# A change to a kernel

A Trainium2 kernel in raw Bass. Each change is traced through the code before it is run; then its result is given, and at the end why.

## The inputs

From the reference program:

~~~python
D_MODEL = 1024
BATCH = 1
SEQ = 256
DEPTH = 2
N_MIXERS = 3
N_HEADS = 8
HEAD_DIM = D_MODEL // N_HEADS
ROT_DIM = HEAD_DIM // 4
ROPE_THETA = 500000.0
MOBA_BLOCK = 256
MOBA_TOPK = 3
Q_CHUNK = 16
POOL_WINDOWS = (2, 4, 8, 16)
N_POOL_GROUPS = len(POOL_WINDOWS)
POOL_GROUP_DIM = D_MODEL // N_POOL_GROUPS
CONV_WIDTH = 3
D_FF = 4 * D_MODEL
NORM_EPS = 1e-6
NEG_INF = -1e30
CHUNK = 64
N_A_LAYERS = DEPTH // 2
N_B_LAYERS = DEPTH - N_A_LAYERS
MLA_HEADS = 8
Q_LORA = 384
KV_LORA = 256
NOPE_DIM = 128
ROPE_DIM = 64
V_DIM = 128
ROPE_THETA_2 = 10000.0
Q_BLOCK = 128
B_HEADS = 16
B_HEAD_DIM = 64
LEFT_CHUNKS = 8
BAND = (LEFT_CHUNKS + 1) * CHUNK
MAX_REL = 256
REL_TABLE = MAX_REL + CHUNK
D_FF_2 = -(-8 * D_MODEL // (3 * 256)) * 256
EPS = 1e-6
_drawn_inputs = setup_inputs
def setup_inputs(seed=0):
    out = dict(first_inputs(seed))
    for name, value in second_inputs(seed + 1).items():
        if name != "x":
            out[name + "_2"] = value
    return out
def setup_inputs(seed=0):
    import zlib
    import numpy as np
    out = dict(_drawn_inputs(seed))
    spreads = {}
    factors = {'norm_mix': 4.478, 'mla_g_q_2': 4.225, 'b_rel_table_2': 3.767}
    for name, (base, spread) in spreads.items():
        noise = np.random.default_rng([zlib.crc32(name.encode()), seed]).standard_normal(out[name].shape)
        drawn = base * np.exp(spread * noise) if base else spread * noise
        out[name] = __import__('jax').numpy.asarray(drawn.astype(out[name].dtype))
    for name, factor in factors.items():
        out[name] = (out[name] * factor).astype(out[name].dtype)
    return out
~~~

## The kernel

This version passes the check below. Parts that the changes do not touch are left out, as marked.

~~~python
from contextlib import ExitStack
import concourse.bass as bass
from concourse import mybir
F32 = mybir.dt.float32
F32R = mybir.dt.float32r
I32 = mybir.dt.int32
ALU = mybir.AluOpType
ACT = mybir.ActivationFunctionType
P = 128
T = 256
TT = T // P
D = 1024
# ... lines 13 to 17 left out
HALF = 512
# ... lines 19 to 29 left out
H1, HD1, ROT1 = 8, 128, 16
QL, KVL, ROT2 = 384, 256, 32
REL = 320
C_IDENT = 0
C_INV = C_IDENT + P
C_CAUSAL = C_INV + ROT1 + ROT2
C_CHUNKED = C_CAUSAL + T
# ... lines 37 to 61 left out
    at = {}
# ... lines 63 to 79 left out
AT = plan()
# ... lines 81 to 83 left out
def place():
    ffn = {AT["ffn0"] + m for m in range(2, 3 * NF)} | {AT["ffn1"] + m for m in range(2, 3 * NF)}
    slot, prev, nth = [], [], []
# ... lines 87 to 106 left out
def two_blocks(nc, a, out):
    with ExitStack() as ctx:
# ... lines 109 to 140 left out
        qk_tok = arena[:, 0:4096].rearrange("p (t n) -> p t n", t=TT)
# ... lines 142 to 154 left out
        V = xs
        V2 = arena[:, 2048:4096].rearrange("p (t n) -> p t n", t=TT)
        ident = const[:, C_IDENT:C_IDENT + P]
        causal = const[:, C_CAUSAL:C_CAUSAL + T]
        chunked = const[:, C_CHUNKED:C_CHUNKED + T]
        inv = const[:, C_INV:C_INV + NA]
        ps = ctx.enter_context(nc.psum_tensor("ps", [P, 8 * HALF], F32))
        def bank(b, lo=0, hi=HALF):
            return ps[:, b * HALF + lo:b * HALF + hi]
        w_loaded = [sem(f"w_loaded{s}") for s in range(SLOTS)]
        hi_ready = sem("hi_ready")
        lo_ready = sem("lo_ready")
        w_used = sem("w_used")
# ... lines 168 to 171 left out
        first_half_lo = sem("first_half_lo")
# ... lines 173 to 198 left out
        qkv_a = sem("qkv_copied_act")
        qkv_v = sem("qkv_copied_dve")
        roped = sem("roped")
        heads_turned = sem("heads_turned")
        heads_copied = sem("heads_copied")
# ... lines 204 to 241 left out
        moba = Attn("moba", 8, 128.0 ** -0.5, 0)
        mla = Attn("mla", 8, 192.0 ** -0.5, 16)
        chk = Attn("chk", 16, 64.0 ** -0.5, 32)
        XR = {"mix0": 0, "mlp0": 1, "mix1": 2, "mlp1": 3, "final": 4, "pre0": 5, "fpre0": 6,
              "kvsrc": 7, "pre1": 7, "fpre1": 8}
        TURN = {"mix0": 0, "mlp0": 1, "mlp1": 2, "pre0": 3, "lora": 4, "fpre0": 5, "kvsrc": 6,
                "pre1": 7, "fpre1": 8}
        XSR = {"mix0": 0, "mlp0": 1, "mix1": 2, "mlp1": 3, "pre0": 4, "lora": 5, "fpre0": 6,
               "kvsrc": 7, "pre1": 8, "fpre1": 9}
        ACTN = {"mix0": 0, "mlp0": 1, "mix1": 2, "mlp1": 3, "pre0": 4, "lora": 5, "fpre0": 6,
                "kvsrc": 7, "pre1": 8, "fpre1": 9}
        ACC = {"wo": 0, "mlp0": 1, "mlp1": 2, "mwo": 3, "ffn0": 4, "bwo": 5, "ffn1": 6}
        BY_QUARTERS = ("mlp0", "mix1", "mlp1", "final", "pre0")
# ... lines 255 to 258 left out
        def quarter(name, p):
            h, t = (p % 2, p // 2) if name in BY_TILES else (p // 2, p % 2)
            return h, t, slice(h * HALF, (h + 1) * HALF)
        def act_quarter(acts, name, p):
            h, t, _ = quarter(name, p)
            return acts[:, 4 * h:4 * h + 4, t * P:(t + 1) * P]
        def by_token(ap):
# ... lines 266 to 271 stand in the diff
        w_gate2 = a["ffn_w_gate_2"].rearrange("l (k p) (n f) -> l n p k f", p=P, f=FC)
        w_up2 = a["ffn_w_up_2"].rearrange("l (k p) (n f) -> l n p k f", p=P, f=FC)
        w_down2 = a["ffn_w_down_2"].rearrange("l (n k p) f -> l n p k f", p=P, k=2)
        def two_rows(w):
# ... lines 276 to 282 stand in the diff
                return a["pool_w"][0].rearrange("g (k p) f -> p (g k) f", p=P)
            if kind == "wa":
                return two_rows(a["mla_w_a_2"][0])[i]
            if kind == "uqr":
# ... lines 287 to 291 left out
            if kind == "mwo":
# ... lines 293 to 295 left out
            if kind == "kvv":
                return a["w_kv_shared_2"].rearrange("(h k p) (n f) -> h n p k f", h=2, p=P, f=HALF)[i % 2, 2 + i // 2]
# ... lines 298 to 303 left out
        row_source = {
            "mix0": a["norm_mix"][0:1, :], "mlp0": a["norm_mlp"][0:1, :], "mix1": a["norm_mix"][1:2, :],
            "pool_scale": a["pool_scale"][0:1, :], "mlp1": a["norm_mlp"][1:2, :],
            "final": a["norm_final"].rearrange("(a n) -> a n", a=1),
# ... lines 308 to 326 left out
        def _(sp):
            def load(c, s, src, width, freed):
                if freed is not None:
                    sp.wait_ge(lo_ready, freed)
                sp.dma_start(raw[:, s, 0:width].rearrange("p (k f) -> p k f", f=src.shape[-1]), src)\
                  .then_inc(w_loaded[s], 16)
            def load_one(c):
                kind, i, width = CHUNKS[c]
                if kind in ("uq", "uqr"):
                    s, n = SLOT[c], QL // P
                    sp.wait_ge(lo_ready, PREV[c] + 1)
                    src = source(kind, i)
                    dst = raw[:, s, 0:width].rearrange("p (k h d) -> p k h d", k=n, d=src.shape[-1])
                    for k in range(n):
                        sp.dma_start(dst[:, k], src[:, k]).then_inc(w_loaded[s], 16)
# ... lines 342 to 355 left out
            for layer in range(2):
# ... lines 357 to 359 left out
                with sp.Fori(0, (NM - 2) // 2) as i:
                    for j in range(4):
                        c = n0 + 3 + j
                        src = w_up1[layer, i * 2 + 2 + j // 2] if j % 2 == 0 else w_down1[layer, i * 2 + 1 + j // 2]
                        sp.wait_ge(lo_ready, i * 4 + (c - 3))
# ... lines 365 to 371 left out
            for layer in range(2):
# ... lines 373 to 375 left out
                with sp.Fori(1, NF - 1) as i:
                    for j, src in enumerate((w_down2[layer, i - 1], w_gate2[layer, i + 1], w_up2[layer, i + 1])):
                        c = n0 + 4 + j
                        sp.wait_ge(lo_ready, i * 3 + (c - 3 + 1 - 3))
# ... lines 380 to 386 left out
            for t in range(TT):
                for h in range(2):
                    sp.wait_ge(x_ready, 4 * 9 + 2 * t + h + 1)
                    cols = slice(h * HALF, (h + 1) * HALF)
                    sp.dma_start(out[0, t * P:(t + 1) * P, cols], x[:, t, cols]).then_inc(out_stored, 16)
# ... lines 392 to 399 left out
        def norm_stat(name, t, what, lo=0, hi=1):
            n = 2 * NORM[name]
            return stat[:, what, n:n + 2, 0] if t is BOTH else stat[:, what, n + t, lo:hi]
# ... lines 403 to 453 left out
        def post_stats(act, sum_squares, root, name, done, acc):
            act.wait_ge(acc_part, 3 * acc + 2)
            sum_squares(name, 0, ps[:, 0:D], D)
            root(name, 0)
# ... lines 458 to 470 stand in the diff
                .then_inc(qrT_copied, 1)
        @block.scalar
        def _(act):
            cursor = [0]
            tables = [0]
            def preload(func):
                n = tables[0]
                tables[0] += 1
                nc.scalar.activation(table[:, n:n + 1], ident[:, 0:1], func)
            def hi_part(s, width, loaded, freed):
                act.wait_ge(w_loaded[s], loaded)
                if freed is not None:
                    act.wait_ge(w_used, freed)
                nc.scalar.activation(whi[:, s, 0:width], raw[:, s, 0:width], ACT.Copy).then_inc(hi_ready, 1)
            def hi_before(c):
                while cursor[0] < NCH and PREV[cursor[0]] < c:
                    hi_next()
            half_done = [0]
            def hi_half():
                q = cursor[0]
                s, n = SLOT[q], half_done[0]
                if n == 0:
                    act.wait_ge(w_loaded[s], 16 * NTH[q])
                    act.wait_ge(w_used, PREV[q] + 1)
                ins = nc.scalar.activation(whi[:, s, n * D:(n + 1) * D], raw[:, s, n * D:(n + 1) * D], ACT.Copy)
# ... lines 496 to 506 left out
            def sum_squares(name, t, src, width, col=0):
                nc.scalar.activation(junk[:, col * HALF:col * HALF + width], src, ACT.Square,
                                     accum_out=norm_stat(name, t, 0, col, col + 1)).then_inc(squares, 1)
            def root(name, t, width=1):
                count = 2 if t is BOTH else 1
                act.wait_ge(var_ready, 2 * NORM[name] + (2 if t is BOTH else t + 1))
# ... lines 513 to 521 left out
            def copy_turned(name, parts=range(4)):
                for p in parts:
                    act.wait_ge(turned, 4 * TURN[name] + p + 1)
                    nc.scalar.activation(act_quarter(act_hi, name, p), bank(4 + p).rearrange("p (k t) -> p k t", t=P),
                                         ACT.Copy).then_inc(act_hi_ready, 1)
            def exponentials(at, h, buffer):
                act.wait_ge(at.maxed, h + 1)
                for t in range(TT):
                    lo, hi = (0, P) if t == 0 else (P, 3 * P)
                    c = at.col + 2 * h + t
                    nc.scalar.activation(probs[:, buffer, lo:hi], probs[:, buffer, lo:hi], ACT.Exp,
                                         bias=soft[:, 1, c:c + 1], scale=at.scale,
                                         accum_out=soft[:, 2, c:c + 1])\
                        .then_inc(at.exped, 1)
            def copy_probs(at, g):
                act.wait_ge(at.p_turned, g + 1)
                nc.scalar.activation(probsT[:, g % 2, :], bank(6, 0, 3 * P), ACT.Copy)\
                    .then_inc(at.p_copied, 1)
# ... lines 540 to 547 stand in the diff
                    g = h - 3
                    if 0 <= g < at.heads:
                        copy_out(at, g)
                    if h < at.heads:
                        exponentials(at, h, h % 3)
                    if h == at.heads - 1:
                        preload(ACT.Sqrt)
                    if due(cursor[0], w_o, h):
                        hi_next()
# ... lines 557 to 566 left out
            def mlp_layer(f, layer):
                n0 = f.first
                def head(i, first):
                    act.wait_ge(w_used, n0 + 1 if first else i * 2 + n0)
# ... lines 571 to 573 left out
                def tail(i, first, last=False):
                    act.wait_ge(f.h_done, i + 1)
                    if not first and not last:
                        act.wait_ge(w_used, i * 2 + (n0 + 1))
# ... lines 578 to 596 left out
            def ffn_layer(f):
# ... lines 598 to 603 left out
                def tail(i, first, last=False):
                    act.wait_ge(f.h_done, i + 1)
                    if not first and not last:
                        act.wait_ge(w_used, i * 3 + (n0 + 2))
# ... lines 608 to 627 left out
                hi_before(n0 + 3 * (NF - 1) + 1)
            act.dma_start(rows[:, 0, :], row_source["mix0"].partition_broadcast(P)
                          .rearrange("q a n -> q (a n)")).then_inc(first_row_loaded, 16)
            copy_turned("mix0", (0, 1))
            for h, landed in enumerate((first_half_loaded, w_loaded[SLOT[0]])):
                act.wait_ge(landed, 16)
                nc.scalar.activation(whi[:, SLOT[0], h * D:(h + 1) * D], raw[:, SLOT[0], h * D:(h + 1) * D],
                                     ACT.Copy).then_inc(hi_ready if h else first_half_hi, 1)
            cursor[0] = 1
            copy_turned("mix0", (2, 3))
            hi_before(0)
            stats("mix0")
            act.wait_ge(angle_ready, 1)
            nc.scalar.activation(sin[:, :, :], red[:, :, :], ACT.Sin).then_inc(trig_ready, 1)
# ... lines 642 to 657 stand in the diff
            mlp_layer(mlp[0], 0)
            hi_before(mlp[0].first + 31)
            stats("mix1")
            for b in range(4):
                act.wait_ge(pooled, b + 1)
                nc.scalar.activation(act_hi[:, 2 * b:2 * b + 2, :].rearrange("p k t -> p (k t)"), bank(4 + b),
                                     ACT.Copy).then_inc(act_hi_ready, 1)
            hi_before(AT["pool"])
# ... lines 666 to 668 left out
            hi_before(mlp[1].first + 31)
            stats("final")
            copy_turned("pre0")
            stats("pre0")
            hi_before(AT["wa"])
            act.wait_ge(scale_ready, 4)
            act.wait_ge(acc_wa, 1)
            nc.scalar.activation(lora[:, 0, :], ps[:, HALF - 352:HALF + 352], ACT.Copy, scale=norm_stat("pre0", 0, 6)).then_inc(lora_a, 1)
            for t in range(TT):
# ... lines 678 to 681 left out
                if t == 0:
                    hi_before(AT["wa"] + 2)
            preload(ACT.Exp)
            for t in range(TT):
                act.wait_ge(turned, 4 * TURN["lora"] + t + 1)
                nc.scalar.activation(act_hi[:, 0:4, t * P:(t + 1) * P],
                                     bank(4 + t).rearrange("p (k t) -> p k t", t=P), ACT.Copy)\
                    .then_inc(act_hi_ready, 1)
            for t in range(TT):
                act.wait_ge(turned, 4 * TURN["lora"] + t + 3)
                nc.scalar.activation(act_hi[:, 4, t * P:(t + 1) * P], bank(6 + t, 0, P), ACT.Copy)\
                    .then_inc(act_hi_ready, 1)
                nc.scalar.activation(krT[:, t * P:(t + 1) * P], bank(6 + t, P, 2 * P), ACT.Copy)\
                    .then_inc(kr_copied, 1)
            for j in range(2):
                c = AT["uq"] + j
                hi_before(c)
                act.wait_ge(w_used, c + 1)
                for b in range(2):
                    h = 4 * j + 2 * b
                    nc.scalar.activation(qT[:, h:h + 2, :].rearrange("p h t -> p (h t)"), bank((0, 6)[j] + b),
                                         ACT.Copy).then_inc(qn_copied, 1)
            copy_qr(act, 0)
            copy_qr(act, 1)
            for j in range(2):
                c = AT["ukv"] + j
                hi_before(c)
                act.wait_ge(w_used, c + 1)
# ... lines 710 to 716 stand in the diff
            stats("fpre0")
            preload(ACT.Silu)
            ffn_layer(ffn[0])
            hi_before(ffn[0].first + 32)
# ... lines 721 to 725 left out
            for n in range(2):
                c = AT["kvv"] + 2 * n
                hi_before(c + 1)
                act.wait_ge(w_used, c + 2)
                nc.scalar.activation(V2[:, 0, n * HALF:(n + 1) * HALF], bank(2 * n), ACT.Copy,
                                     scale=norm_stat("kvsrc", 0, 6)).then_inc(vs_copied, 1)
            copy_turned("pre1")
            hi_before(AT["bq"] + 2)
            pair_step(chk, 0)
            hi_before(AT["bq"] + 3)
# ... lines 736 to 739 left out
            hi_before(AT["bwo"] + 3)
# ... lines 741 to 747 left out
        def _(dve):
# ... lines 749 to 754 left out
            def lo_part(s, width, value):
                dve.wait_ge(hi_ready, value)
                nc.vector.tensor_tensor(wlo[:, s, 0:width], raw[:, s, 0:width], whi[:, s, 0:width].bitcast(F32),
                                        ALU.subtract).then_inc(lo_ready, 1)
            def lo_before(c):
                while cursor[0] < NCH and PREV[cursor[0]] < c:
                    lo_next()
            half_done = [0]
            def lo_half():
# ... lines 764 to 766 left out
                cols = slice(n * D, (n + 1) * D)
# ... lines 768 to 770 left out
                if n:
                    ins.then_inc(lo_ready, 1)
# ... lines 773 to 780 left out
            def mean_square(name, t, widths=(D,), before=None):
                dve.wait_ge(squares, squares_after(name, 1 if t is BOTH else t))
# ... lines 783 to 786 left out
                ins.then_inc(var_ready, 2 if t is BOTH else 1)
            def inverse_root(name, t, widths=(D,), mean=True, before=None):
# ... lines 789 to 793 left out
                dve.wait_ge(root_ready, 2 * NORM[name] + (2 if t is BOTH else t + 1))
# ... lines 795 to 806 left out
            def norm(name):
                inverse_root(name, BOTH)
                wait_row(dve, name)
                for p in range(4):
                    h, t, cols = quarter(name, p)
                    scaled(xs[:, t, cols], x[:, t, cols], name, t, row(name)[:, cols]).then_inc(xs_ready, 1)
# ... lines 813 to 832 left out
            def gained(name, p):
                h, t, cols = quarter(name, p)
# ... lines 835 to 850 left out
            def residual(done, acc, scales=None, then=None):
                for p in range(4):
                    h, t, cols = quarter(then, p)
                    dve.wait_ge(*((acc_part, 3 * acc + p + 1) if p < 3 else (w_used, done)))
# ... lines 855 to 864 left out
            def post(name, before=None, then=None):
                wait_row(dve, name)
                for t in range(TT):
# ... lines 868 to 870 left out
                    for h in range(2):
                        cols = slice(h * HALF, (h + 1) * HALF)
                        nc.vector.scalar_tensor_tensor(out=x[:, t, cols], in0=xs[:, t, cols],
                                                       scalar=norm_stat(name, t, 6), in1=x[:, t, cols],
                                                       op0=ALU.mult, op1=ALU.add).then_inc(x_ready, 1)
# ... lines 876 to 878 left out
            def rope(src, dst, c, s, n, tmp):
                x1, x2 = src
                y1, y2 = dst
                nc.vector.tensor_tensor(tmp[0], x1, c, ALU.mult)
                nc.vector.tensor_tensor(tmp[1], x2, s, ALU.mult)
                nc.vector.tensor_tensor(tmp[2], x2, c, ALU.mult)
                link(nc.vector.tensor_tensor(tmp[3], x1, s, ALU.mult))
                nc.vector.tensor_tensor(y1, tmp[0], tmp[1], ALU.subtract)
                return nc.vector.tensor_tensor(y2, tmp[2], tmp[3], ALU.add)
            def maxima(at, h, mask, buffer, b):
                c = at.col + 2 * h
# ... lines 890 to 895 left out
                nc.vector.tensor_scalar(soft[:, 1, c:c + 2], soft[:, 0, c:c + 2], -at.scale, None,
                                        ALU.mult).then_inc(at.maxed, 1)
            def normalized(at, g, buffer):
                dve.wait_ge(at.exped, 2 * g + 2)
                c = at.col + 2 * g
                link(nc.vector.reciprocal(soft[:, 3, c:c + 2], soft[:, 2, c:c + 2]))
                for t in range(TT):
                    lo, hi = (0, P) if t == 0 else (P, 3 * P)
                    ins = nc.vector.tensor_scalar(probs[:, buffer, lo:hi], probs[:, buffer, lo:hi],
                                                  soft[:, 3, c + t:c + t + 1], None, ALU.mult)
                ins.then_inc(at.normed, 1)
            def split_out(at, k):
# ... lines 908 to 915 stand in the diff
                        maxima(at, h, mask, h % 3, 4 + h % 2)
                    g = h - 1
                    if 0 <= g < at.heads:
                        normalized(at, g, g % 3)
                    g = h - 3
                    if 0 <= g < at.heads:
                        split_out(at, g)
                    if h and due(cursor[0], w_o, h - 1):
                        lo_next()
            def pair_maxima(at, j, masks):
                for e in range(2):
                    mask = masks(2 * j + e)
# ... lines 928 to 938 left out
            def mlp_layer(f):
                n0 = f.first
                def square(i, first=False):
# ... lines 942 to 944 left out
                    nc.vector.tensor_tensor(hf, relu, relu, ALU.mult).then_inc(f.h_done, 1)
# ... lines 946 to 960 left out
            def ffn_layer(f, name):
                n0 = f.first
                def scale_gate(i, value, first=False):
                    dve.wait_ge(w_used, value)
# ... lines 965 to 968 left out
                def gated(i, value, first=False):
                    dve.wait_ge(f.act_done, i + 1)
                    dve.wait_ge(w_used, value)
                    if not first:
                        dve.wait_ge(f.lo_done, i)
                    nc.vector.tensor_tensor(hf, relu, bank(5), ALU.mult).then_inc(f.h_done, 1)
# ... lines 975 to 999 left out
            for h, done in enumerate((first_half_lo, lo_ready)):
                dve.wait_ge(hi_ready if h else first_half_hi, 1)
                cols = slice(h * D, (h + 1) * D)
                nc.vector.tensor_tensor(wlo[:, SLOT[0], cols], raw[:, SLOT[0], cols],
                                        whi[:, SLOT[0], cols].bitcast(F32), ALU.subtract).then_inc(done, 1)
            cursor[0] = 1
            split_turned("mix0", (2, 3))
            lo_before(0)
            late_roots("mix0")
# ... lines 1009 to 1011 left out
            for t in range(TT):
                nc.vector.tensor_scalar(ang[:, t, 0:ROT1], inv[:, 0:ROT1], pos_f[:, 0, t:t + 1], None, ALU.mult)
                ins = nc.vector.tensor_scalar(ang[:, t, ROT1:NA], inv[:, ROT1:NA], pos_f[:, 1, t:t + 1], None,
                                              ALU.mult)
            link(ins)
            link(nc.vector.tensor_scalar(turns[:, :, :], ang[:, :, :], INV_2PI, MAGIC, ALU.mult, ALU.add))
            link(nc.vector.tensor_scalar(turns[:, :, :], turns[:, :, :], -MAGIC, None, ALU.add))
            src = ang
            for n, part in enumerate((PI_A, PI_B, PI_C)):
                dst = red2 if n % 2 else red
                link(nc.vector.scalar_tensor_tensor(out=dst[:, :, :], in0=turns[:, :, :], scalar=-part,
                                                    in1=src[:, :, :], op0=ALU.mult, op1=ALU.add))
                src = dst
            link(nc.vector.tensor_scalar(red[:, :, :], red[:, :, :], PI_SAFE, -PI_SAFE, ALU.min, ALU.max))
            dve.sem_inc(angle_ready, 1)
            link(nc.vector.scalar_tensor_tensor(out=red2[:, :, :], in0=red[:, :, :], scalar=-1.0,
                                                in1=red[:, :, :], op0=ALU.mult, op1=ALU.max))
            nc.vector.tensor_scalar(red2[:, :, :], red2[:, :, :], -1.0, HALF_PI, ALU.mult, ALU.add)\
                .then_inc(angle_ready, 1)
# ... lines 1031 to 1053 stand in the diff
            late_roots("mlp0", square=True)
            mlp_layer(mlp[0])
            lo_before(mlp[0].first + 31)
            residual(mlp[0].first + 32, ACC["mlp0"], "mlp0")
# ... lines 1058 to 1063 left out
            lo_before(AT["pool"])
            wait_row(dve, "pool_scale")
            for p in range(4):
                h, t, cols = quarter("mlp1", p)
                dve.wait_ge(*((pool_part, p + 1) if p < 3 else (w_used, AT["pool"] + 1)))
                link(nc.vector.tensor_tensor(xs[:, t, cols], bank(2 * t + h), row("pool_scale")[:, cols], ALU.mult))
                nc.vector.tensor_tensor(x[:, t, cols], x[:, t, cols], xs[:, t, cols], ALU.add).then_inc(x_ready, 1)
# ... lines 1071 to 1075 left out
            lo_before(mlp[1].first + 31)
            residual(mlp[1].first + 32, ACC["mlp1"], "mlp1")
            wait_row(dve, "final")
            inverse_root("final", BOTH)
            for p in range(4):
                h, t, cols = quarter("pre0", p)
                scaled(x[:, t, cols], x[:, t, cols], "final", t, row("final")[:, cols]).then_inc(x_ready, 1)
# ... lines 1083 to 1088 left out
            for t in range(TT):
                if t == 1:
                    lo_before(AT["wa"] + 2)
                    dve.wait_ge(w_used, AT["wa"] + 4)
                    nc.vector.tensor_scalar(lora[:, 1, :], ps[:, D + HALF - 352:D + HALF + 352],
                                            norm_stat("pre0", 1, 6), None, ALU.mult).then_inc(lora_v, 1)
# ... lines 1095 to 1119 left out
            lo_before(AT["uqr"])
            dve.wait_ge(w_used, AT["uqr"] + 1)
# ... lines 1122 to 1124 left out
            lo_before(AT["uq"])
# ... lines 1126 to 1132 left out
            lo_before(AT["uq"] + 1)
            for j in range(2):
                c = AT["ukv"] + j
                lo_before(c)
# ... lines 1137 to 1143 stand in the diff
            diagonals("fpre0")
            ffn_layer(ffn[0], "fpre0")
            lo_before(ffn[0].first + 32)
            post("fpost0", "fpre0", "kvsrc")
# ... lines 1148 to 1153 left out
            for j in range(4):
                lo_before(AT["kvk"] + j)
                dve.wait_ge(w_used, AT["kvk"] + j + 1)
                nc.vector.tensor_tensor(kT[:, 2 * j:2 * j + 2, :], by_token(bank(4 + j % 2)), scales_2, ALU.mult)\
                    .then_inc(kT_copied, 1)
            for n in range(2):
                c = AT["kvv"] + 2 * n
                lo_before(c + 1)
                dve.wait_ge(w_used, c + 2)
                nc.vector.tensor_scalar(V2[:, 1, n * HALF:(n + 1) * HALF], bank(2 * n + 1),
                                        norm_stat("kvsrc", 1, 6), None, ALU.mult).then_inc(v_copied, 1)
            split_turned("pre1")
            def copy_queries(j):
                dve.wait_ge(w_used, AT["bq"] + j + 1)
                nc.vector.tensor_tensor(qT[:, 2 * j:2 * j + 2, :], by_token(bank((4, 5, 1, 0)[j])), scales_2,
                                        ALU.mult).then_inc(qT_copied, 1)
# ... lines 1170 to 1187 left out
            lo_before(AT["bwo"] + 2)
# ... lines 1189 to 1194 left out
        def _(pe):
            def wait_chunk(value):
                pe.wait_ge(lo_ready, value)
            def product(dst, left, right, start, stop, **kw):
                nc.tensor.matmul(dst, lhsT=left[0], rhs=right[0], start=start, stop=False, **kw)
                nc.tensor.matmul(dst, lhsT=left[0], rhs=right[1], start=False, stop=False, **kw)
                return nc.tensor.matmul(dst, lhsT=left[1], rhs=right[0], start=False, stop=stop, **kw)
            def slot(c):
                s = SLOT[c]
                return (whi[:, s, :], wlo[:, s, :])
            def cols(w, lo, hi):
                return (w[0][:, lo:hi], w[1][:, lo:hi])
            def acts(k, lo=0, hi=T):
                return (act_hi[:, k, lo:hi], act_lo[:, k, lo:hi])
# ... lines 1209 to 1215 stand in the diff
                                     start=True, stop=True)
            def turn(name, blocks=((0, 4), (4, 8))):
                if name == "mix0":
                    pe.wait_ge(const_loaded, 16)
                    for _ in range(8):
                        nc.tensor.matmul(bank(7, 0, P), lhsT=ident, rhs=ident, start=True, stop=True)
                for p in range(4):
# ... lines 1223 to 1227 left out
                    for k in range(k0, k1):
                        ins = nc.tensor.transpose(bank(4 + p, (k - k0) * P, (k - k0 + 1) * P),
                                                  xs[:, t, k * P:(k + 1) * P], ident)
# ... lines 1231 to 1233 left out
            def wait_acts(name, count=4):
                pe.wait_ge(act_lo_ready, 4 * ACTN[name] + count)
            QUARTERS = [(h, t) for h in range(2) for t in range(TT)]
            TILES = [(h, t) for t in range(TT) for h in range(2)]
            def rows_out(w, k0, left, first, last, final=None, rows_of=(0, 1)):
                for n, (half, t) in enumerate(final or TILES):
# ... lines 1240 to 1263 left out
            def head_out(first, k, final, tiles=range(TT)):
# ... lines 1265 to 1267 left out
                if k == KT - 1:
                    rows_out(slot(c), k - 1, lambda k, t: acts(k, t * P, (t + 1) * P), False, True, final, (1,))\
                        .then_inc(w_used, 1)
                else:
                    at = (k % 2) * D
                    for t in tiles:
                        for half in range(2):
                            ins = product(bank(2 * t + half), acts(k, t * P, (t + 1) * P),
                                          cols(slot(c), at + half * HALF, at + (half + 1) * HALF),
                                          start=k == 0, stop=False, skip_group_check=True)
                    if k % 2 and tiles[-1] == TT - 1:
                        ins.then_inc(w_used, 1)
            def turn_probs(at, g, buffer):
                pe.wait_ge(at.normed, g + 1)
                if g >= 1:
                    pe.wait_ge(at.p_copied, g)
                for b in range(3):
# ... lines 1285 to 1294 stand in the diff
                        for t in range(TT):
                            lo, hi = (0, P) if t == 0 else (P, 3 * P)
                            ins = score(h, t, bank(4 + h % 2, lo, hi))
                        ins.then_inc(at.scored, 1)
                    if h < 4:
                        keep_busy(BUSY[at][h], 7)
                    g = h - 2
                    if 0 <= g < at.heads:
                        turn_probs(at, g, g % 3)
                    g = h - 3
                    if 0 <= g < at.heads:
                        pe.wait_ge(at.p_copied, g + 1)
                        if g >= 1:
                            pe.wait_ge(at.o_lo, g)
                        o = bank(7, 0, T)
                        nc.tensor.matmul(o, lhsT=value(g, 0), rhs=probsT[:, g % 2, 0:T], start=True, stop=False)
                        nc.tensor.matmul(o[:, P:T], lhsT=value(g, 1), rhs=probsT[:, g % 2, T:3 * P],
                                         start=False, stop=True).then_inc(at.mixed, 1)
                    k = h - 4
                    if 0 <= k < KT - 1:
                        pe.wait_ge(at.o_lo, k + 1)
                        head_out(w_o, k, final)
                pe.wait_ge(at.o_lo, KT)
                head_out(w_o, KT - 1, final)
            def pair_scores(at, score, j):
# ... lines 1320 to 1352 left out
            def mlp_layer(f, norm):
                n0 = f.first
                def up(c, i, value, first=False, second=False):
                    wait_chunk(value)
                    if not first and not second:
                        pe.wait_ge(f.act_done, i)
                    tiles_out(slot(c), 5 if first else 4, norm if first else None).then_inc(w_used, 1)
                def down(c, i, value, first=False, last=False):
                    wait_chunk(value)
                    pe.wait_ge(f.lo_done, i + 1)
                    hi, lo = (last_hhi, last_hlo) if last else (hhi, hlo)
                    rows_out(slot(c), 0, lambda k, t: (hi[:, k, t * P:(t + 1) * P], lo[:, k, t * P:(t + 1) * P]),
                             first, last, QUARTERS if last else None).then_inc(w_used, 1)
# ... lines 1366 to 1374 left out
            def ffn_layer(f, norm):
                n0 = f.first
                def gate_up(c, i, value, first=False):
                    wait_chunk(value)
                    if not first:
                        pe.wait_ge(f.scaled, i)
                    tiles_out(slot(c), 4, norm if first else None).then_inc(w_used, 1)
                    if first:
                        spread_scales(norm)
                    wait_chunk(value + 1)
                    if not first:
                        pe.wait_ge(f.h_done, i)
                    tiles_out(slot(c + 1), 5).then_inc(w_used, 1)
                def down(c, i, value, first=False, last=False):
                    wait_chunk(value)
                    pe.wait_ge(f.lo_done, i + 1)
                    hi, lo = (last_hhi, last_hlo) if last else (hhi, hlo)
                    rows_out(slot(c), 0, lambda k, t: (hi[:, k, t * P:(t + 1) * P], lo[:, k, t * P:(t + 1) * P]),
                             first, last, TILES if last else None).then_inc(w_used, 1)
                gate_up(n0, 0, n0 + 1, True)
                gate_up(n0 + 2, 1, n0 + 3)
                down(n0 + 4, 0, n0 + 5, first=True)
                with pe.Fori(2, NF) as i:
                    gate_up(n0 + 5, i, i * 3 + (n0 + 6 - 6))
# ... lines 1399 to 1455 stand in the diff
            keep_busy(15, 7)
            for kk in range(KT):
                if kk % 4 == 0:
                    pe.wait_ge(xs_ready, 4 * XSR["mix1"] + 2 + 2 * (kk // 4))
# ... lines 1460 to 1470 left out
            for n, (h, t) in enumerate(QUARTERS):
                wait_acts("mix1", 2 * h + 2)
                for g in (2 * h, 2 * h + 1):
                    for k in range(2):
                        ins = product(bank(2 * t + h, (g % 2) * FC, (g % 2 + 1) * FC),
                                      acts(2 * g + k, t * P, (t + 1) * P),
                                      cols(slot(c), (2 * g + k) * FC, (2 * g + k + 1) * FC),
                                      start=k == 0, stop=k == 1)
                ins.then_inc(pool_part if n < 3 else w_used, 1)
# ... lines 1480 to 1482 left out
            for t in range(TT):
                for j in range(4):
# ... lines 1485 to 1494 left out
                    if t == 1:
                        ins.then_inc(w_used, 1)
# ... lines 1497 to 1509 left out
            ins.then_inc(w_used, 1)
            for j in range(2):
# ... lines 1512 to 1518 left out
                ins.then_inc(w_used, 1)
# ... lines 1520 to 1526 left out
            for j in range(2):
# ... lines 1528 to 1534 left out
                for h in range(4):
                    for k in range(2):
                        product(bank(h // 2, (h % 2) * T, (h % 2 + 1) * T),
                                cols(slot(c), k * D + h * 256, k * D + h * 256 + 128), acts(3 + k),
                                start=k == 0, stop=k == 1)
                for t in range(TT):
                    for k in range(2):
                        vals = tuple(w[:, k * D:(k + 1) * D].rearrange("p (h d) -> p h d", d=256)[:, :, 128:256]
                                     for w in slot(c))
                        ins = product(bank(2 + t), acts(3 + k, t * P, (t + 1) * P), vals, start=k == 0, stop=k == 1)
                ins.then_inc(w_used, 1)
            pe.wait_ge(qn_copied, 4)
            pe.wait_ge(qrT_copied, 2)
            pe.wait_ge(kn_copied, 4)
            pe.wait_ge(v_copied, 4)
            def mla_score(h, t, o):
                nc.tensor.matmul(o, lhsT=qT[:, h, t * P:(t + 1) * P], rhs=kT[:, h, keys(t)], start=True, stop=False)
# ... lines 1552 to 1558 stand in the diff
            for j in range(4):
                c = AT["kvk"] + j
                wait_chunk(c + 1)
                if j >= 2:
                    pe.wait_ge(kT_copied, j - 1)
                tiles_out(slot(c), 4 + j % 2, "kvsrc" if j == 0 else None).then_inc(w_used, 1)
                if j == 0:
                    spread_scales("kvsrc")
            for n in range(2):
                for kh in range(2):
                    c = AT["kvv"] + 2 * n + kh
                    wait_chunk(c + 1)
                    for t in range(TT):
                        for k in range(4):
                            ins = product(bank(2 * n + t), acts(4 * kh + k, t * P, (t + 1) * P),
                                          cols(slot(c), k * HALF, (k + 1) * HALF),
                                          start=kh == 0 and k == 0, stop=kh == 1 and k == 3)
                    ins.then_inc(w_used, 1)
# ... lines 1577 to 1586 left out
            for j in range(4):
                c = AT["bq"] + j
                wait_chunk(c + 1)
                if j < 2:
                    tiles_out(slot(c), 4 + j, "pre1" if j == 0 else None).then_inc(w_used, 1)
# ... lines 1592 to 1598 left out
                tiles_out(slot(c), 3 - j, columns=(1,)).then_inc(w_used, 1)
# ... lines 1600 to 1623 left out
        at = C_BAND + g * 3 * P
# ... lines 1625 to 1647 left out
~~~

## The check

Each version is built for the chip and then run in the instruction-level simulator with its race detector on. The run must end, and the outputs must be finite and agree with the reference within bounds. A version can fail by a data race, a semaphore race, a deadlock, NaN or inf, wrong values, a read of memory that it has not written, or a refusal by the build. The simulator fills memory that was never written with NaN and refuses most reads of bytes that still belong to an earlier tile.

## Change 1, to the kernel above

~~~diff
--- before.py
+++ after.py
@@ -266,6 +266,7 @@
             return ap.rearrange("p (f t) -> p f t", t=T)
         scales_2 = scale_row[:, :].unsqueeze(1).broadcast_to([P, 2, T])
         block = ctx.enter_context(nc.Block())
+        QKV_ORDER = (0, 2, 1, 3, 4, 5)
         w_qkv = a["attn_w_qkv"][0].rearrange("(h k p) (n f) -> h n p k f", h=2, p=P, f=HALF)
         w_up1 = a["mlp_w_up"].rearrange("l (k p) (n f) -> l n p k f", p=P, f=FC)
         w_down1 = a["mlp_w_down"].rearrange("l (n k p) f -> l n p k f", p=P, k=2)
@@ -276,7 +277,7 @@
             return w.rearrange("(n k p) f -> n p k f", p=P, k=2)
         def source(kind, i):
             if kind == "qkv":
-                return w_qkv[i % 2, i // 2]
+                return w_qkv[i % 2, QKV_ORDER[i // 2]]
             if kind == "wo":
                 return two_rows(a["attn_w_o"][0])[i]
             if kind == "pool":
@@ -458,13 +459,14 @@
             act.wait_ge(w_used, done)
             sum_squares(name, 1, ps[:, D:2 * D], D)
             root(name, 1)
-        def copy_heads(act, n):
+        def copy_heads(act, i):
+            n = QKV_ORDER[i]
             dst = qT if n < 2 else kT
             for b in range(2):
-                act.wait_ge(heads_turned, 2 * n + b + 1)
+                act.wait_ge(heads_turned, 2 * i + b + 1)
                 h = 4 * (n % 2) + 2 * b
                 nc.scalar.activation(dst[:, h:h + 2, :].rearrange("p h t -> p (h t)"),
-                                     bank(4 + 2 * (n % 2) + b), ACT.Copy).then_inc(heads_copied, 1)
+                                     bank(4 + 2 * (i % 2) + b), ACT.Copy).then_inc(heads_copied, 1)
         def copy_qr(act, j):
             act.wait_ge(qr_turned, j + 1)
             nc.scalar.activation(qrT[:, 2 * j:2 * j + 2, :].rearrange("p h t -> p (h t)"), bank(4 + j), ACT.Copy)\
@@ -540,8 +542,9 @@
             def copy_out(at, k):
                 act.wait_ge(at.mixed, k + 1)
                 nc.scalar.activation(act_hi[:, k, :], bank(7, 0, T), ACT.Copy).then_inc(at.o_hi, 1)
-            def attention(at, w_o):
+            def attention(at, w_o, fill):
                 for h in range(at.heads + 3):
+                    fill(h)
                     g = h - 2
                     if 0 <= g < at.heads:
                         copy_probs(at, g)
@@ -642,16 +645,23 @@
             act.wait_ge(angle_ready, 2)
             nc.scalar.activation(cos[:, :, :], red2[:, :, :], ACT.Sin).then_inc(trig_ready, 1)
             act.wait_ge(scale_ready, 2)
-            for n in range(6):
-                hi_before(2 * n + 1)
-                act.wait_ge(w_used, 2 * n + 2)
+            def copy_qkv(i):
+                n = QKV_ORDER[i]
+                hi_before(2 * i + 1)
+                act.wait_ge(w_used, 2 * i + 2)
                 dst = qk_tok[:, 0, n * HALF:(n + 1) * HALF] if n < 4 else V[:, 0, (n - 4) * HALF:(n - 3) * HALF]
-                nc.scalar.activation(dst, bank(2 * (n % 2)), ACT.Copy, scale=norm_stat("mix0", 0, 6))\
+                nc.scalar.activation(dst, bank(2 * (i % 2)), ACT.Copy, scale=norm_stat("mix0", 0, 6))\
                     .then_inc(qkv_a, 1)
-                if n >= 3:
-                    copy_heads(act, n - 3)
-            copy_heads(act, 3)
-            attention(moba, AT["wo"])
+            for i in range(5):
+                copy_qkv(i)
+                if i >= 3:
+                    copy_heads(act, i - 3)
+            copy_heads(act, 2)
+            def last_values(h):
+                if h == 2:
+                    copy_heads(act, 3)
+                    copy_qkv(5)
+            attention(moba, AT["wo"], last_values)
             hi_before(AT["wo"] + 2)
             copy_turned("mlp0")
             stats("mlp0")
@@ -710,7 +720,7 @@
                 for b in range(2):
                     nc.scalar.activation(kT[:, 4 * j + 2 * b:4 * j + 2 * b + 2, :].rearrange("p h t -> p (h t)"),
                                          bank(b), ACT.Copy).then_inc(kn_copied, 1)
-            attention(mla, AT["mwo"])
+            attention(mla, AT["mwo"], lambda h: None)
             hi_before(AT["mwo"] + 2)
             post_stats(act, sum_squares, root, "post0", AT["mwo"] + 4, ACC["mwo"])
             copy_turned("fpre0")
@@ -908,8 +918,9 @@
                 dve.wait_ge(at.o_hi, k + 1)
                 nc.vector.tensor_tensor(act_lo[:, k, :], bank(7, 0, T), act_hi[:, k, :].bitcast(F32),
                                         ALU.subtract).then_inc(at.o_lo, 1)
-            def attention(at, masks, w_o):
+            def attention(at, masks, w_o, fill):
                 for h in range(at.heads + 4):
+                    fill(h)
                     if h < at.heads:
                         mask = masks(h)
                         dve.wait_ge(at.scored, h + 1)
@@ -1031,23 +1042,30 @@
             def trig(table, lo, hi, heads):
                 return table[:, :, lo:hi].unsqueeze(2).broadcast_to([P, TT, heads, hi - lo])
             dve.wait_ge(trig_ready, 2)
-            for n in range(6):
-                lo_before(2 * n + 1)
-                dve.wait_ge(w_used, 2 * n + 2)
+            def copy_qkv(i):
+                n = QKV_ORDER[i]
+                lo_before(2 * i + 1)
+                dve.wait_ge(w_used, 2 * i + 2)
                 dst = qk_tok[:, 1, n * HALF:(n + 1) * HALF] if n < 4 else V[:, 1, (n - 4) * HALF:(n - 3) * HALF]
-                nc.vector.tensor_scalar(dst, bank(2 * (n % 2) + 1), norm_stat("mix0", 1, 6), None, ALU.mult)\
+                nc.vector.tensor_scalar(dst, bank(2 * (i % 2) + 1), norm_stat("mix0", 1, 6), None, ALU.mult)\
                     .then_inc(qkv_v, 1)
                 if n < 4:
-                    dve.wait_ge(qkv_v, n + 1)
-                    dve.wait_ge(qkv_a, n + 1)
+                    dve.wait_ge(qkv_v, i + 1)
+                    dve.wait_ge(qkv_a, i + 1)
                     v4 = qk_tok[:, :, n * HALF:(n + 1) * HALF].rearrange("p t (h d) -> p t h d", d=HD1)
                     halves = (v4[:, :, :, 0:ROT1], v4[:, :, :, ROT1:2 * ROT1])
                     tmp = [rope_tmp[:, q, 0:TT * 4 * ROT1].rearrange("p (t h d) -> p t h d", t=TT, d=ROT1)
                            for q in range(4)]
                     rope(halves, halves, trig(cos, 0, ROT1, 4), trig(sin, 0, ROT1, 4), ROT1, tmp)\
                         .then_inc(roped, 1)
+            for i in range(5):
+                copy_qkv(i)
+            lo_before(11)
+            def last_values(h):
+                if h == 3:
+                    copy_qkv(5)
             dve.wait_ge(masks_loaded, 16)
-            attention(moba, lambda h: (causal[:, P:T], causal), AT["wo"])
+            attention(moba, lambda h: (causal[:, P:T], causal), AT["wo"], last_values)
             lo_before(AT["wo"] + 2)
             residual(AT["wo"] + 4, ACC["wo"], then="mlp0")
             split_turned("mlp0")
@@ -1137,7 +1155,7 @@
                 dve.wait_ge(w_used, c + 1)
                 for t in range(TT):
                     nc.vector.tensor_copy(V[:, t, j * HALF:(j + 1) * HALF], bank(2 + t)).then_inc(v_copied, 1)
-            attention(mla, lambda h: (chunked[:, P:T], chunked), AT["mwo"])
+            attention(mla, lambda h: (chunked[:, P:T], chunked), AT["mwo"], lambda h: None)
             lo_before(AT["mwo"] + 2)
             post("post0", None, "fpre0")
             split_turned("fpre0")
@@ -1209,7 +1227,7 @@
             BUSY = {"mlp1": (2, 3, 3, 2, 1), "pre0": (9, 1, 1, 1, 1), "mlp0": (0, 1, 1, 0, 1),
                     "fpre0": (4, 1, 6, 1, 2), "kvsrc": (8, 1, 6, 1, 2),
                     "fpre1": (4, 1, 6, 1, 2),
-                    moba: (0, 0, 2, 7), mla: (0, 0, 2, 1)}
+                    moba: (0, 0, 0, 0), mla: (0, 0, 2, 1)}
             def keep_busy(n, b):
                 for _ in range(n):
                     nc.tensor.matmul(bank(b, 0, T), lhsT=ident, rhs=const[:, C_BAND:C_BAND + T],
@@ -1285,10 +1303,9 @@
                     ins = nc.tensor.transpose(bank(6, b * P, (b + 1) * P),
                                               probs[:, buffer, b * P:(b + 1) * P], ident)
                 ins.then_inc(at.p_turned, 1)
-            def attention(at, score, value, w_o, final):
+            def attention(at, score, value, w_o, final, fill):
                 for h in range(at.heads + 3):
-                    if h == 2 and at is moba:
-                        qkv_done()
+                    fill(h)
                     if h < at.heads:
                         if h >= 2:
                             pe.wait_ge(at.maxed, h - 1)
@@ -1399,57 +1416,66 @@
                     down(n0 + 7, i - 1, i * 3 + (n0 + 8 - 6))
                 down(n0 + 32, NF - 1, n0 + 33, last=True)
             turn("mix0")
-            for n in range(6):
-                for kh in range(2):
-                    c = 2 * n + kh
-                    if c == 0:
-                        wait_acts("mix0", 2)
-                        for h in range(2):
-                            pe.wait_ge(*((lo_ready, 1) if h else (first_half_lo, 1)))
-                            for t in range(TT):
-                                for k in range(2 * h, 2 * h + 2):
-                                    ins = product(bank(t), acts(k, t * P, (t + 1) * P),
-                                                  cols(slot(c), k * HALF, (k + 1) * HALF), start=k == 0, stop=False)
-                        ins.then_inc(w_used, 1)
-                        continue
-                    wait_chunk(c + 1)
-                    if n >= 2 and kh == 0:
-                        pe.wait_ge(qkv_a, n - 1)
-                        pe.wait_ge(qkv_v, n - 1)
-                    if n == 0:
-                        wait_acts("mix0", 2 * kh + 2)
-                    for t in range(TT):
-                        for k in range(4):
-                            ins = product(bank(2 * (n % 2) + t), acts(4 * kh + k, t * P, (t + 1) * P),
-                                          cols(slot(c), k * HALF, (k + 1) * HALF),
-                                          start=kh == 0 and k == 0, stop=kh == 1 and k == 3)
+            def qkv_products(i, kh):
+                c = 2 * i + kh
+                if c == 0:
+                    wait_acts("mix0", 2)
+                    for h in range(2):
+                        pe.wait_ge(*((lo_ready, 1) if h else (first_half_lo, 1)))
+                        for t in range(TT):
+                            for k in range(2 * h, 2 * h + 2):
+                                ins = product(bank(t), acts(k, t * P, (t + 1) * P),
+                                              cols(slot(c), k * HALF, (k + 1) * HALF), start=k == 0, stop=False)
                     ins.then_inc(w_used, 1)
-                if n >= 2:
-                    g = n - 2
-                    pe.wait_ge(roped, g + 1)
-                    if g == 0:
-                        wait_acts("mix0")
-                    if g >= 2:
-                        pe.wait_ge(heads_copied, 2 * (g - 1))
-                    for b in range(2):
-                        for h in range(2):
-                            for t in range(TT):
-                                col = g * HALF + (2 * b + h) * HD1
-                                ins = nc.tensor.transpose(
-                                    bank(4 + 2 * (g % 2) + b, h * T + t * P, h * T + (t + 1) * P),
-                                    qk_tok[:, t, col:col + HD1], ident)
-                        ins.then_inc(heads_turned, 1)
+                    return
+                wait_chunk(c + 1)
+                if i >= 2 and kh == 0:
+                    pe.wait_ge(qkv_a, i - 1)
+                    pe.wait_ge(qkv_v, i - 1)
+                if i == 0:
+                    wait_acts("mix0", 2 * kh + 2)
+                for t in range(TT):
+                    for k in range(4):
+                        ins = product(bank(2 * (i % 2) + t), acts(4 * kh + k, t * P, (t + 1) * P),
+                                      cols(slot(c), k * HALF, (k + 1) * HALF),
+                                      start=kh == 0 and k == 0, stop=kh == 1 and k == 3)
+                ins.then_inc(w_used, 1)
+            def turn_heads(i):
+                n = QKV_ORDER[i]
+                pe.wait_ge(roped, i + 1)
+                if i == 0:
+                    wait_acts("mix0")
+                if i >= 2:
+                    pe.wait_ge(heads_copied, 2 * (i - 1))
+                for b in range(2):
+                    for h in range(2):
+                        for t in range(TT):
+                            col = n * HALF + (2 * b + h) * HD1
+                            ins = nc.tensor.transpose(
+                                bank(4 + 2 * (i % 2) + b, h * T + t * P, h * T + (t + 1) * P),
+                                qk_tok[:, t, col:col + HD1], ident)
+                    ins.then_inc(heads_turned, 1)
+            for i in range(5):
+                qkv_products(i, 0)
+                qkv_products(i, 1)
+                if i >= 2:
+                    turn_heads(i - 2)
+            qkv_products(5, 0)
             pe.wait_ge(heads_copied, 6)
-            def qkv_done():
-                pe.wait_ge(heads_copied, 8)
-                pe.wait_ge(qkv_a, 6)
-                pe.wait_ge(qkv_v, 6)
+            def last_values(h):
+                if h == 2:
+                    turn_heads(3)
+                    qkv_products(5, 1)
+                    pe.wait_ge(heads_copied, 8)
+                if h == 4:
+                    pe.wait_ge(qkv_a, 6)
+                    pe.wait_ge(qkv_v, 6)
             def keys(t):
                 return slice(0, (t + 1) * P)
             attention(moba,
                       lambda h, t, o: nc.tensor.matmul(o, lhsT=qT[:, h, t * P:(t + 1) * P], rhs=kT[:, h, keys(t)],
                                                        start=True, stop=True),
-                      lambda h, k: V[:, k, h * HD1:(h + 1) * HD1], AT["wo"], QUARTERS)
+                      lambda h, k: V[:, k, h * HD1:(h + 1) * HD1], AT["wo"], QUARTERS, last_values)
             turn("mlp0")
             mlp_layer(mlp[0], "mlp0")
             pe.wait_ge(masks_loaded, 16)
@@ -1552,7 +1578,7 @@
                 lo = 64 * (h % 2)
                 return nc.tensor.matmul(o, lhsT=qrT[lo:lo + 64, h // 2, t * P:(t + 1) * P],
                                         rhs=krT[lo:lo + 64, keys(t)], start=False, stop=True)
-            attention(mla, mla_score, lambda h, k: V[:, k, h * HD1:(h + 1) * HD1], AT["mwo"], TILES)
+            attention(mla, mla_score, lambda h, k: V[:, k, h * HD1:(h + 1) * HD1], AT["mwo"], TILES, lambda h: None)
             turn("fpre0")
             ffn_layer(ffn[0], "fpre0")
             turn("kvsrc")
~~~

### Trace

1. Diff hunks, in order.
   - `QKV_ORDER = (0, 2, 1, 3, 4, 5)` is added.
   - `source("qkv")` picks column block `QKV_ORDER[i // 2]`.
   - `copy_heads` takes position `i`. It waits `heads_turned` at `2*i+b+1` and reads bank `4 + 2*(i%2) + b`.
   - ACT `attention` gains `fill(h)` first in each trip.
   - ACT qkv: positions 0..4 run before attention. `copy_heads(3)` and `copy_qkv(5)` move to `fill(2)`.
   - ACT, DVE and PE mla attention get an empty fill.
   - DVE `attention` gains `fill(h)`. Positions 0..4 run first, then `lo_before(11)`, and `copy_qkv(5)` moves to `fill(3)`.
   - PE: `BUSY[moba]` becomes zeros, and `fill` replaces the `qkv_done` call.
   - PE qkv: positions 0..4, then chunk 10. `fill(2)` does `turn_heads(3)`, chunk 11 and `heads_copied` 8. `fill(4)` waits `qkv_a` and `qkv_v` 6.

2. Does the permutation hold together? Position 1 loads block 2 (k, heads 0..3) and position 2 loads block 1 (q, heads 4..7). `copy_heads(1)`: n=2, `dst = kT`, h=0 and 2, banks 6 and 7. `copy_heads(2)`: n=1, `dst = qT`, h=4 and 6, banks 4 and 5. `turn_heads(1)` reads `col = 2*512 + ...` and writes banks 6 and 7. DVE and ACT store at `n*HALF` and read bank pair `2*(i%2)`, which is what `qkv_products` writes. Data and banks agree.

3. Are heads 0 and 1 ready when the first scores run? They need qT and kT for heads 0..3, from positions 0 and 1. PE waits `heads_copied` 6, which covers positions 0, 1 and 2, and so frees banks 4 and 5 for scores h=0 and h=1. Closed by `pe.wait_ge(heads_copied, 6)`.

4. Do the late turn and products disturb a bank? At h=2, `turn_heads(3)` writes banks 6 and 7. Its wait is `heads_copied` 4, meaning position 1 is copied out. `turn_probs` for g=0 writes bank 6 later in that trip, after `pe.wait_ge(heads_copied, 8)`; the output into bank 7 first comes at h=3. Chunk 10 starts banks 2 and 3 after `qkv_a` and `qkv_v` reach 4, and chunk 11 adds to them with `start=False`. Scores in between use banks 4 and 5, so `has_written` bits in banks 2 and 3 are not cleared. `head_out` touches banks 0..3 first at h=4, after the waits for 6.

5. Is V in place for the product at h=3? Head 0 uses `V[:, :, 0:128]`, from position 4. ACT issues `copy_qkv(4)` before `copy_heads(2)`, whose increments PE waited for. ScalarE's queue is strict FIFO per the Trainium skill's TensorE page. The DVE half was issued before its maxima, and PE waits `at.maxed` 2 at h=3. Heads 4..7 need position 5, first read at h=7, behind the waits for 6 at h=4.

6. Now the chunk splitting. On both engines the condition is `while cursor[0] < NCH and PREV[cursor[0]] < c`. Before the diff, ACT ran `hi_before(11)` and DVE ran `lo_before(11)` at n=5, both ahead of attention. After it, ACT's last call ahead of attention is at i=4: `hi_before(9)`. `hi_before(11)` now sits inside `copy_qkv(5)`, at h=2 of attention. DVE however still calls `lo_before(11)` ahead of attention. Are the two bounds different sets of chunks?

7. `place()` is mostly left out, so the slot rule is read from visible waits. In the mlp loader, chunk C = c + 4i waits `lo_ready` at `i*4 + (c - 3)` = C-3. `load_one` shows the form `PREV[c] + 1`, hence PREV = C-4: four rotating slots there. The only exception set visible is `ffn`. Taking the same rotation for the first chunks, `hi_before(9)` reaches chunk 12 (PREV 8) and stops at 13 (PREV 9). `lo_before(11)` reaches chunk 14 (PREV 10). With another rotation length the numbers shift but the gap of two chunks stays, as slots last held by chunks 9 and 10 are reused.

8. What does DVE need for chunk 13? `lo_part` does `dve.wait_ge(hi_ready, value)`, and the subtraction reads `whi[:, s, ...]`, so it cannot go on before ACT wrote that chunk's high part. ACT has made 13 high parts (chunks 0..12), so `hi_ready` stands at 13 and chunk 13 needs 14. `lo_next` itself is left out, but a low part must follow its high part.

9. Can ACT produce chunk 13 while DVE waits? ACT after `copy_heads(2)` enters attention. h=0: `fill(0)` does nothing, `copy_probs` and `copy_out` are skipped as g is negative, then `exponentials(at, 0, 0)` does `act.wait_ge(at.maxed, 1)`. The `due(...)` call to `hi_next()` comes only after that in the trip. `fill(2)` is two trips later.

10. Who raises `at.maxed`? Only DVE's `maxima`, ending in `.then_inc(at.maxed, 1)`, called inside DVE `attention`. That is issued after `lo_before(11)` on the same in-order queue. So DVE waits for `hi_ready` 14, ACT waits for `maxed` 1, and neither can move.

11. Could PE break the ring? PE does chunk 10, scores h=0 and h=1, then at h=2 waits `maxed` 1 or, earlier in the fill, `heads_copied` 8, which ACT raises at its h=2. It raises `w_used` and `scored`, but never `hi_ready` or `maxed`. Nor does SP. The ring stands.

12. Would chunk 11 have needed that call? With four slots its PREV is 7, covered by `lo_before(9)`. The early call therefore buys PE nothing here and only asks for chunks 13 and 14.

13. Remaining hunks: `BUSY[moba]` zeros issue no matmuls, and the empty mla fills change nothing. DVE `fill(3)` precedes `maxima` 3 and needs `w_used` 12, which PE gives at h=2; that part is consistent.

14. Forecast: data, banks and V ordering look sound, but DVE's `lo_before(11)` ahead of attention wants high parts that ACT makes only after `maxed` 1. The ring does not depend on timing. The remaining doubt is the unseen `place()` and `lo_next`. A deadlock is expected first.

Verdict before the run: it deadlocks (chance of passing: 8 in 100).

### Result

The version deadlocked.

~~~text
DeadlockException: Deadlock detected!
simulate(): machine quiescent with 11 timeline(s) still parked — deadlock:
  Core 0: DVE waits for ACT, ACT waits for DVE.
  The program has branches, so an instruction said to be still to come may never run.
  Core 0: DVE is stuck at I-1537 (TensorTensor, kernel.py:767): hi_ready (Sem104) is 13 and must be >= 14. ACT I-572 (Activation, kernel.py:486) would add 1, but comes 3 instructions after I-568, where ACT is stuck; 66 more instructions would add to it.
  Core 0: ACT is stuck at I-568 (Activation, kernel.py:534): moba_maxed (Sem189) is 0 and must be >= 1. DVE I-1545 (TensorScalarPtr, kernel.py:906) would add 1, but comes 7 instructions after I-1537, where DVE is stuck; 7 more instructions would add to it.
  Core 0: PL is stuck at I-385 (DMACopy, kernel.py:424): row_used (Sem114) is 1 and must be >= 2. DVE I-1665 (EventSemaphore, just before kernel.py:858) would add 1, but comes 89 instructions after I-1537, where DVE is stuck; 14 more instructions would add to it.
  Core 0: PE is stuck at I-3214 (EventSemaphore, just before kernel.py:1476): heads_copied (Sem151) is 6 and must be >= 8. ACT I-580 (Activation, kernel.py:468) would add
~~~

## Trying a fix

Steps 6 to 10 found it: DVE I-1537 is `lo_before(11)` asking for chunk 13's high part (`hi_ready` 13, needs 14), while ACT I-568 is the first exponential, waiting for `moba_maxed`. The early call must go; `copy_qkv(5)` already repeats it at `fill(3)`.

~~~diff
--- before.py
+++ after.py
@@ -1061,5 +1061,4 @@
             for i in range(5):
                 copy_qkv(i)
-            lo_before(11)
             def last_values(h):
                 if h == 3:
~~~

DVE now reaches its first `maxima` and raises `maxed`, so ACT goes on to make chunks 13 and 14, at the latest in `fill(2)`, before DVE asks for them in `fill(3)`. PE's chunk 11 is likely split by `lo_before(9)`. Chunks 13 and 14 reuse slots that PE released before the scores. The risk is the left-out `due`, which might ask for a later chunk too early, or a race in the late value copies that the deadlock hid. Chance of passing: 88 in 100.

The patched version passed the check.

The run confirms that dropping the early `lo_before(11)` cures the deadlock with the late value block kept; the patched version was not run on a chip. It adds no wait and gives up only DVE's low parts of chunks 13 and 14 ahead of attention. The forecast guessed at left-out lines: which slots those chunks reuse rests on `place()`, and `due` may have DVE ask for them before `fill(3)`. The zeros in `BUSY[moba]` were not tested alone.

## Why change 1 failed

The rule comes from `lo_part`, which begins with `dve.wait_ge(hi_ready, value)`: every low part needs ACT's high part first. So DVE must not, ahead of a `maxima`, ask for a high part that ACT makes only behind the `exponentials` that wait for that `maxima`. In the passing kernel `hi_before(2 * n + 1)` and `lo_before(2 * n + 1)` both reached 11 before either engine entered attention.

A chip would hang too (not run): the Trainium skill's page on debugging hangs lists unsatisfiable semaphore waits as a cause, and no timing breaks this one.

The trace in hindsight. The forecast was right, and by the real cause. Step 6 found the unequal bounds; steps 8 to 10 closed the ring.

Step 7 guessed four rotating slots because `place()` is left out, and step 8 took the body of `lo_next` on trust. The message agrees with what they led to. Step 12 also leaned on the guess. PE stopped at the `heads_copied` wait for 8, after `qkv_products(5, 1)`, so chunk 11's low part was already there. That it did not need the wider call follows from the `hi_ready` count: `hi_before(9)` reached chunk 12, and `lo_before(9)` tests the same `PREV`. The patched version, which drops the call, passed; that also supports steps 3 to 5, on banks and V.

To carry over. When work is moved from before a loop into its trips on several engines, compare how far each engine's split cursor gets before the loop: ahead of its loop, DVE must not ask for the low part of a chunk whose high part ACT makes only behind a wait that only DVE's loop can meet. A wider `lo_before` bound closes no such ring if no high part that it asks for waits, directly or through PE, for work that DVE issues later.
